# A change to a kernel

A Trainium2 kernel in raw Bass. Each change is traced through the code before it is run; then its result is given, and at the end why.

## The inputs

From the reference program:

~~~python
D_MODEL = 1024
BATCH = 1
SEQ = 512
DEPTH = 1
CHUNK = 64
Q_BLOCK = 128
EPS = 1e-6
DN_HEADS = 8
DN_DK = 128
DN_DV = 128
DN_CONV = 4
MLA_HEADS = 8
MLA_NOPE = 128
MLA_ROPE = 64
MLA_DV = 128
MLA_KV_RANK = 256
ROPE_THETA = 10000.0
D_FF = 2816
FFN_CONV = 3
DN_QK = DN_HEADS * DN_DK
DN_V = DN_HEADS * DN_DV
MLA_QD = MLA_HEADS * (MLA_NOPE + MLA_ROPE)
MLA_VD = MLA_HEADS * MLA_DV
IN_SPLITS = (DN_QK, DN_QK, DN_V, DN_V, DN_HEADS, DN_HEADS, MLA_QD, MLA_KV_RANK, MLA_ROPE, D_MODEL, D_MODEL)
D_IN = DN_QK * 2 + DN_V * 2 + DN_HEADS * 2 + MLA_QD + MLA_KV_RANK + MLA_ROPE + 2 * D_MODEL
PLE_DIM = 256
BRANCH_WIDTH = D_MODEL // 2
N_BRANCH = 4
SG_BLOCK = 128
SG_GROUPS = 4
SG_WIDTH = BRANCH_WIDTH
GLA_HEADS = 4
GLA_DK = 64
GLA_DV = BRANCH_WIDTH // GLA_HEADS
GLA_RANK = 16
GLA_TAU = 16.0
ATT_HEADS = 8
ATT_HD = BRANCH_WIDTH // ATT_HEADS
ATT_BAND = 9
MAX_REL = 256
REL_TABLE = CHUNK + MAX_REL
CONV_WIDTH = BRANCH_WIDTH
CONV_K = 31
D_FF_2 = 4 * D_MODEL
def setup_inputs(seed=0):
    out = dict(first_inputs(seed))
    for name, value in second_inputs(seed + 1).items():
        if name != "x":
            out[name + "_2"] = value
    return out
def setup_inputs(seed=0):
    import zlib
    import numpy as np
    out = dict(_drawn_inputs(seed))
    spreads = {}
    factors = {'norm1_w': 8.0,
     'dn_norm_w': 8.0,
     'mla_kv_norm_w': 8.0,
     'mla_w_uk': 3.143,
     'mla_q_norm_w': 8.0,
     'mla_k_norm_w': 8.0,
     'norm2_w': 7.398,
     'ffn_conv_b': 26.603,
     'sg_ln_g_2': 35.832,
     'sg_ln_b_2': 64.0,
     'gla_b_a_2': 16.563,
     'gla_norm_g_2': 31.984,
     'conv_dw_b_2': 70.896,
     'conv_ln_g_2': 200.0,
     'conv_ln_b_2': 200.0,
     'b_gate_2': 51.735,
     'norm3_g_2': 200.0,
     'b_ple_gate_2': 200.0,
     'norm1_g_2': 5.079,
     'sg_b_2': 25.296,
     'gla_w_a2_2': 4.927,
     'att_rel_bias_2': 31.533,
     'norm2_g_2': 8.0,
     'p_2': 8.0,
     'w_ple_gate_2': 8.0,
     'w_ple_2': 8.0}
    for name, (base, spread) in spreads.items():
        noise = np.random.default_rng([zlib.crc32(name.encode()), seed]).standard_normal(out[name].shape)
        drawn = base * np.exp(spread * noise) if base else spread * noise
        out[name] = __import__('jax').numpy.asarray(drawn.astype(out[name].dtype))
    for name, factor in factors.items():
        out[name] = (out[name] * factor).astype(out[name].dtype)
    return out
~~~

## The kernel

This version passes the check below. Parts that the changes do not touch are left out, as marked.

~~~python
from contextlib import ExitStack
import numpy as np
import concourse.bass as bass
from concourse import mybir
P = 128
S = 512
NT = 57
F32 = mybir.dt.float32
I32 = mybir.dt.int32
F32R = mybir.dt.float32r
ALU = mybir.AluOpType
ACT = mybir.ActivationFunctionType
AX = mybir.AxisListType.X
EPS = 1e-6
C_ID, C_ONE, C_P, C_HS, C_NA, C_NB, C_AM, C_LV, C_SEL, C_COL = 0, 128, 256, 384, 640, 768, 896, 960, 1728, 2752
NCONST = C_COL + 16
K_EPS, K_QB, K_INV, K_ONE, K_HPI, K_ZERO = 0, 1, 2, 3, 4, 5
# ... lines 18 to 46 left out
class Queue:
    def __init__(self, sem):
        self.sem, self.n, self.items, self.seen = sem, 0, [], {}
    def wait(self, after):
        for t in flat(after):
            if self.seen.get(id(t[0]), 0) < t[1]:
                self.seen[id(t[0])] = t[1]
                self.items.append(("w", t))
    def do(self, fn, after=(), sig=True):
        self.wait(after)
        if sig:
            self.n += 1
        self.items.append(("i", fn, self.sem if sig else None, 1))
        return (self.sem, self.n) if sig else None
    def dma(self, out, in_, ch, after=()):
        self.wait(after)
        ch.n += 16
        self.items.append(("i", lambda e: e.dma_start(out, in_), ch.sem, 16))
        return (ch.sem, ch.n)
    def play(self, eng):
        for it in self.items:
# ... lines 68 to 86 left out
        self.bufs, self.free, self.at = bufs, [None] * len(bufs), 0
        self.held = [False] * len(bufs)
    def get(self):
        n = len(self.bufs)
        i = next(j % n for j in range(self.at, self.at + n) if not self.held[j % n])
        self.at = i + 1
        self.held[i] = True
        return i, self.bufs[i], self.free[i]
    def put(self, i, tok):
        self.free[i] = tok
        self.held[i] = False
# ... lines 98 to 110 left out
def run(*gens):
    for g in gens:
        for _ in g:
            pass
def weave(main, side, n_main, n_side):
    live = [True, True]
    acc = 0.0
    while live[0] or live[1]:
        if live[0]:
            try:
                next(main)
            except StopIteration:
                live[0] = False
        acc += n_side / n_main
        while live[1] and (acc >= 1 or not live[0]):
            acc -= 1
            try:
                next(side)
            except StopIteration:
                live[1] = False
class Pair:
    def __init__(self, hi, lo):
        self.hi, self.lo = hi, lo
        self.tok = [None] * len(hi)
# ... lines 135 to 138 left out
        self.sp, self.ac, self.low_queue = sp, ac, low_queue
# ... lines 140 to 142 left out
        split, kk, n, parts = self.order[self.nd]
        i, buf, fr = self.raw.get()
# ... lines 145 to 150 left out
        split, kk, n, parts = self.order[self.ns]
# ... lines 152 to 164 left out
        for _ in range(min(3, len(self.order or ()))):
            self.load()
        for _ in range(min(2, len(self.order or ()))):
            self.part()
    def get(self, split, kk, n, parts):
        k = self.k
        self.k += 1
        self.seen.append((split, kk, n, parts))
        if self.order is None or len(self.order) <= k:
            self.order = self.seen
        while self.nd <= k:
            self.load()
        while self.ns <= k:
            self.part()
        while self.nd < min(k + 5, len(self.order)) and not all(self.raw.held):
            self.load()
        while self.ns < min(k + 3, self.nd) and not (self.order[self.ns][0] and all(self.high.held)):
            self.part()
        return self.parted.pop(k) if split else self.loaded.pop(k)
def build(nc, D, out, order):
    ctx = ExitStack()
    with ctx:
# ... lines 187 to 190 left out
        CST = sb("cst", [P, NCONST])
# ... lines 192 to 194 left out
        HHI = sb("hhi", [P, 8, S], F32R)
        HLO = sb("hlo", [P, 8, S], F32R)
# ... lines 197 to 199 left out
        MOD = sb("mod", [P, 64])
        SM = sb("small", [P, 512])
# ... lines 202 to 208 left out
        A = over("arena", 0, NT, F32)
        def pair(name, hi, lo):
            ts_ = [[], []]
            for j, runs in enumerate((hi, lo)):
                for a, n in runs:
                    t = over(f"{name}{j}_{a}", a, n, F32R)
                    ts_[j] += [t[:, i, :] for i in range(n)]
            return Pair(*ts_)
        PS = [ctx.enter_context(nc.psum_tensor(f"ps{i}", [P, S], F32)) for i in range(8)]
        pe, ve, ac, po, sp = (Queue(sem(f"s_{n}")) for n in ("pe", "ve", "ac", "po", "sp"))
        nch = [0]
        def channel():
            nch[0] += 1
            return Channel(sem(f"dma{nch[0]}"))
        ident = CST[:, C_ID:C_ID + P]
        ones = CST[:, C_ONE:C_ONE + P]
        def kcol(k, n=P):
            return CST[0:n, C_COL + k:C_COL + k + 1]
        PL = Ring([PS[i] for i in range(3)])
        PA = Ring([PS[i] for i in range(3, 8)])
        SR = Ring([SCR[:, i, :] for i in range(NSC)])
        low_share = [3]
        W = Weights(order, [RAW[:, i, :] for i in range(3)], [channel() for _ in range(3)],
                    [WHI[:, i, :] for i in range(3)], [WLO[:, i, :] for i in range(3)], sp, ac,
                    lambda k: po if k % low_share[0] == 0 else ve)
        HP = Pair([HHI[:, i, :] for i in range(8)], [HLO[:, i, :] for i in range(8)])
        def mm(o, l, r, start, stop, after=(), sig=False):
            return pe.do(lambda e: e.matmul(o, l, r, start=start, stop=stop), after, sig)
        def tr(o, i, after=(), sig=False, n=P):
            return pe.do(lambda e: e.transpose(o, i, CST[0:n, C_ID:C_ID + n]), after, sig)
        def act(o, i, f, after=(), bias=0.0, scale=1.0, accum=None):
            kw = {} if accum is None else {"accum_out": accum}
            return ac.do(lambda e: e.activation(o, i, f, bias=bias, scale=scale, **kw), after)
        def tt(q, o, a, b, op, after=()):
            return q.do(lambda e: e.tensor_tensor(o, a, b, op), after)
        def ts(q, o, a, s1, s2, op0, op1=None, after=()):
            if op1 is None:
                return q.do(lambda e: e.tensor_scalar(o, a, s1, None, op0), after)
            return q.do(lambda e: e.tensor_scalar(o, a, s1, s2, op0, op1), after)
        def stt(o, a, s, b, op0, op1, after=()):
            return ve.do(lambda e: e.scalar_tensor_tensor(out=o, in0=a, scalar=s, in1=b, op0=op0, op1=op1), after)
        def cp(q, o, i, after=()):
            return q.do(lambda e: e.tensor_copy(o, i), after)
        def ms(q, o, v, after=()):
            return q.do(lambda e: e.memset(o, v), after)
        def now():
            return [(q.sem, q.n) for q in (pe, ve, ac, po)]
        def split(pr, k, val, after, q):
            t1 = act(pr.hi[k], val, ACT.Copy, after)
            t2 = tt(q, pr.lo[k], val, pr.hi[k].bitcast(F32), ALU.subtract, [t1, after])
            pr.tok[k] = [t1, t2]
            return t2
        def rows(w, k0, kn, c0, n):
            return w[k0 * P:(k0 + kn) * P, c0:c0 + n].rearrange("(k p) n -> p k n", p=P)
        def mm3(o, wh, wl, xh, xl, start, stop, after=(), sig=False):
# ... lines 264 to 271 left out
        def linear(w, kn, c0, ncol, X, evac, m0=0, r0=0, parts=None, wide=1, fresh=False):
# ... lines 273 to 321 left out
        def rinv(srcs, dim, out_, ofree, bias=None, lhs=None):
            bi, bk, fr = PA.get()
            for n, (src, stok) in enumerate(srcs):
                si, sc, sf = SR.get()
                t = act(sc, src, ACT.Square, [stok, sf])
                l = ones if lhs is None or lhs[n] is None else lhs[n]
                t = mm(bk[:, :], l, sc, n == 0, n == len(srcs) - 1, [t, fr if n == 0 else None], sig=True)
                SR.put(si, t)
            t1 = act(out_, bk[:, :], ACT.Ln, [t, ofree], bias=kcol(K_EPS), scale=1.0 / dim)
            PA.put(bi, t1)
            return act(out_, out_, ACT.Exp, t1, scale=-0.5, bias=0.0 if bias is None else bias)
        class Squares:
            def __init__(self, tile, free):
                self.tile, self.tok, self.free = tile, None, free
            def add(self, src, after, q):
                if self.tok is None:
                    self.tok = act(self.tile, src, ACT.Square, [after, self.free])
                    return
                si, sc, sf = SR.get()
                t = act(sc, src, ACT.Square, [after, sf])
                self.tok = tt(q, self.tile, self.tile, sc, ALU.add, [t, self.tok])
                SR.put(si, self.tok)
            def rinv(self, dim, out_, ofree):
                bi, bk, fr = PA.get()
                t = mm(bk[:, :], ones, self.tile, True, True, [self.tok, fr], True)
                t1 = act(out_, bk[:, :], ACT.Ln, [t, ofree], bias=kcol(K_EPS), scale=1.0 / dim)
                PA.put(bi, t1)
                return act(out_, out_, ACT.Exp, t1, scale=-0.5)
# ... lines 350 to 354 left out
        ADA0 = [A[:, 21 + 16 * i:37 + 16 * i, :].rearrange("p (k a) n -> p k (a n)", k=8) for i in range(2)]
        ada_in = []
# ... lines 357 to 406 left out
        SC = MOD[:, 48:56]
        bi, bk, fr = PA.get()
        t = tr(bk[:, 0:8], CROW, [t_c, t_cst], True, n=8)
        t_sc = act(SC, bk[:, 0:8], ACT.Silu, t)
# ... lines 411 to 413 left out
        x_tok = [None] * 8
        sq = Squares(A[:, 56, :], None)
# ... lines 416 to 424 left out
        t_spill = ac.dma(D["xs1"].rearrange("k p n -> p k n"), A[:, 8:16, :], chs1, x_tok)
        t_cols = []
        bi, bk, fr = PA.get()
# ... lines 428 to 431 left out
        bi, bk, fr = PA.get()
        t = tr(bk[:, 0:P], ROW[4], [fr], True)
        t_cols.append(cp(ve, COL[:, 4, :], bk[:, 0:P], t))
        PA.put(bi, t_cols[-1])
        t_rowfree = t
        def col(name, j=0, n=P):
            g, r = colpos[name]
            return COL[0:n, g, r + j:r + j + 1]
        def cols(name, n):
            g, r = colpos[name]
            return COL[:, g, r:r + n]
# ... lines 443 to 468 stand in the diff
            g0, r0 = colpos["b_ada"]
            t = tt(ve, o, bk[:, 0:8], COL[:, g0, r0 + part * 8:r0 + part * 8 + 8], ALU.add, [t, t_cols])
            PA.put(bi, t)
            if part in (1, 4):
                nm = "n1" if part == 1 else "n2"
                t = stt(o, o, 1.0, cols(nm, 8), ALU.add, ALU.mult, t)
            mod_tok[part] = t
        def modcol(part, k):
# ... lines 477 to 487 stand in the diff
            si, ri, sf = SR.get()
            t_r = sq_.rinv(dim, ri, sf)
            for k in range(len(src)):
                s2, sc, sf2 = SR.get()
                t = valf(k, sc, src[k], ri, [t_r, stok[k], sf2])
                SR.put(s2, split(pr, k, sc, [t, free], ve if k % 2 else po))
            SR.put(si, t)
        def modulated(shift, scale):
            def f(k, sc, src, ri, after):
                t = tt(po if k % 2 else ve, sc, src, ri, ALU.mult, after)
                return act(sc, sc, ACT.Identity, [t, mod_tok[shift], mod_tok[scale]], bias=modcol(shift, k),
                           scale=modcol(scale, k))
            return f
        def gained(name):
            def f(k, sc, src, ri, after):
                return stt(sc, src, col(name, k), ri, ALU.mult, ALU.mult, after)
            return f
        normed(XT, x_tok, sq, 1024, modulated(0, 1), HP, None)
        t_xfree = [(ve.sem, ve.n), t_spill, t_rowfree, t_x0free, t_adafree]
        w_in = D["w_in"][0]
        QB, KB, VB = 0, 8, 16
        qkv_tok = [None] * 24
        def dn_evac(c):
            def f(m, bk, t):
                dst = A[:, c, :]
                si, sc, sf = SR.get()
                t0 = act(sc, bk[:, :], ACT.Copy, [t, sf, t_cols], scale=col("dnc", 3 * 24 + c))
                for j in (2, 1, 0):
                    s = 3 - j
                    t0 = stt(sc[:, s:S], bk[:, 0:S - s], col("dnc", j * 24 + c), sc[:, s:S], ALU.mult, ALU.add, t0)
                qkv_tok[c] = act(dst, sc, ACT.Silu, [t0, t_xfree])
                SR.put(si, qkv_tok[c])
                return t0
            return f
        def qkv(*more):
            for h in range(8):
                for b in range(3):
# ... lines 525 to 531 stand in the diff
        t_alog = po.dma(SM[0:8, 0:1], D["dn_a_log"].rearrange("z (h o) -> (z h) o", o=1), chd)
        t_alog = po.dma(SM[0:8, 1:2], D["dn_dt_bias"].rearrange("z (h o) -> (z h) o", o=1), chd)
        t_ea = act(SM[0:8, 2:3], SM[0:8, 0:1], ACT.Exp, t_alog)
        t_ea = ts(ve, SM[0:8, 2:3], SM[0:8, 2:3], -1.0, None, ALU.mult, after=t_ea)
# ... lines 536 to 544 left out
        run(linear(w_in, 8, 0, 256, HP, ab_evac, fresh=True, parts=lambda g: (
            [(rows(w_in, 0, 8, 4096, 32), 0), (rows(w_in, 0, 8, 4104, 96), 32)] if g == 0 else
            [(rows(w_in, 0, 8, 0, P), 0)])))
# ... lines 548 to 560 left out
        more = chain(*(ada(p_) for p_ in (2, 3, 4, 5)))
        first = qkv(more)
        for _ in range(5):
# ... lines 564 to 566 left out
        bi, bk, fr = PA.get()
        for j, (src, tk) in enumerate(((BT, t_bt), (GC, t_gc), (DG, t_dg))):
# ... lines 569 to 575 left out
        def b4(x):
            return x.rearrange("p (b c) -> p b c", b=4)
# ... lines 578 to 696 left out
        def prep_pairs():
            for h in range(0, 8, 2):
                yield from both(prep(h, 0), prep(h + 1, 1))
        ON = [A[:, 42 + h, :] for h in range(8)]
        QR = [A[:, 50 + j, :] for j in range(4)]
        CKV = [A[:, 54 + j, :] for j in range(2)]
# ... lines 703 to 705 left out
        MR = MC + 256
        GD = MR + 64
        qn_tok, qr_tok, ck_tok, kr_tok = [None] * 8, [None] * 4, [None] * 2, [None]
# ... lines 709 to 714 left out
        def rope_evac(j):
            def f(m, bk, t):
                qr_tok[j] = act(QR[j], bk[:, :], ACT.Copy, [t, t_xfree])
                return qr_tok[j]
            return f
        def small_proj():
            for j in range(4):
                yield from linear(w_in, 8, 0, P, HP, rope_evac(j),
                                  parts=lambda g: [(rows(w_in, 0, 8, MQ + (2 * j + e) * 192 + 128, 64), 64 * e)
                                                   for e in range(2)])
# ... lines 725 to 731 stand in the diff
        O3 = A[:, QB:QB + 8, :]
        o_tok = []
        rec_end = []
        def recur():
            s_tok = [t_s0] * 8
            vn_free = [t_s0, t_s0]
            for n in range(8):
                pr, r = n // 2, n % 2
# ... lines 740 to 773 left out
                to = act(O3[:, :, n * 64:n * 64 + 64], obk[:, :].rearrange("p (h c) -> p h c", h=8), ACT.Copy, t_o)
                PA.put(ob, to)
                o_tok.append(to)
                yield
            rec_end.append([new, t])
        def mla_proj():
            for j in range(4):
                def nope(m, bk, t):
                    qn_tok[2 * j + m] = act(ON[2 * j + m], bk[:, :], ACT.Copy, [t, prep_all])
# ... lines 783 to 789 stand in the diff
        CS, SN = A[:, 21, :], A[:, 22, :]
        V3 = A[:, 8:16, :].rearrange("p (b a) n -> p b (a n)", b=4)
        PR = Ring([A[:, 24 + i, :] for i in range(2)])
        PT = Ring([A[:, 26 + i, :] for i in range(3)])
        MX = Ring([SM[:, 256 + 4 * i:260 + 4 * i] for i in range(8)])
        chp = channel()
        POSI = A[:, 23, :].bitcast(I32)
        t = ac.dma(POSI, spread(D["positions"][0, :], 0, P), chp, rec_end)
        t = cp(ve, CS, POSI, [t, rec_end])
        t = ts(ve, CS, CS, kcol(K_INV), None, ALU.mult, after=[t, t_cst])
# ... lines 800 to 809 left out
        si, sc, sf = SR.get()
# ... lines 811 to 814 left out
        t_rope = [t_cs, t_sn]
        def rope(x, xt):
            bi, bk, fr = PA.get()
            t = mm(bk[:, :], CST[:, C_P:C_P + P], x, True, True, [xt, fr], True)
            si, sc, sf = SR.get()
            t1 = tt(ve, sc, bk[:, :], SN, ALU.mult, [t, sf, t_rope])
            PA.put(bi, t1)
            t2 = tt(po, x, x, CS, ALU.mult, [t, t_rope])
            t3 = tt(po, x, x, sc, ALU.add, [t1, t2])
            SR.put(si, t3)
            return t3
        def hs(e):
            return CST[:, C_HS + e * P:C_HS + e * P + P]
        v_tok = []
# ... lines 829 to 836 stand in the diff
            yield
            for n in range(2):
                i, buf, v, wt = W.get(False, 2, S, [(rows(D["mla_w_uv"][0], 0, 2, n * S, S), 0)])
                for b in range(4):
                    bi, bk, fr = PA.get()
                    for k in range(2):
                        t = mm(bk[:, :], CKV[k][:, b * P:(b + 1) * P], v[:, k, :], k == 0, k == 1,
                               [wt, fr, ck_tok[k]], sig=(k == 1))
                    v_tok.append(cp(ve, V3[:, b, n * S:(n + 1) * S], bk[:, :], [t, rec_end]))
# ... lines 846 to 853 left out
            SQ = [KN[0], KN[1], A[:, 26, :]]
            t = rec_end
            for j in range(4):
                st = [act(SQ[n], x, ACT.Square, [xt, t]) for n, (x, xt) in enumerate(
# ... lines 858 to 861 left out
                for e, (bi, bk, fr) in enumerate(banks):
                    mm(bk[:, :], ones, SQ[e], True, False, [st, fr])
                    tm = mm(bk[:, :], hs(e), SQ[2], False, True, (), True)
                    t_r = act(SQ[e], bk[:, :], ACT.Ln, tm, bias=kcol(K_EPS), scale=1.0 / 192)
# ... lines 866 to 880 left out
        def probs(src, L, scale, after, done, free):
            mi, mx, mf = MX.get()
            t = ve.do(lambda e: e.tensor_reduce(mx[:, 0:1], src, AX, ALU.max), [after, mf, free])
            t = ts(ve, mx[:, 1:2], mx[:, 0:1], -scale, None, ALU.mult, after=t)
            pi, pr, pf = PR.get()
# ... lines 886 to 888 left out
        def turned(state, L, free):
            mi, mx, pi, pr, t_e = state
# ... lines 891 to 903 left out
        def mla_head(h):
            e = h % 2
            rs = slice(64 * e, 64 * e + 64)
            wi, buf, v, wt = W.get(False, 2, P, [(rows(D["mla_w_uk"][0], 0, 2, h * P, P), 0)])
            bi, bk, fr = PA.get()
            for k in range(2):
# ... lines 910 to 922 stand in the diff
            PA.put(bi, t_kn)
            t_kz = tt(ve, KZ[e][rs], KR[rs], ri[rs], ALU.mult, [t_r, kq["r"], kz_free[e], kq["z"]])
            SR.put(si, t_kz)
            yield
            ob, obk, ofr = PA.get()
            def scores(i):
                L = (i + 1) * P
# ... lines 930 to 935 left out
            t_s, st = scores(0)
            yield
            for i in range(4):
                L = (i + 1) * P
# ... lines 940 to 943 left out
                ti, pt, t_p = turned(st, L, rec_end)
                st = ahead
# ... lines 946 to 957 left out
        on_tok = [None] * 8
        def o_norms():
            for g in range(0, 8, 2):
                got = []
                for h in (g, g + 1):
                    si, ri, sf = SR.get()
                    got.append((si, ri, act(ri, A[:, QB + h, :], ACT.Square, [o_tok, sf])))
                yield
                for h, (si, ri, t) in zip((g, g + 1), got):
                    o = A[:, QB + h, :]
                    bi, bk, fr = PA.get()
                    t = mm(bk[:, :], ones, ri, True, True, [t, fr], True)
                    t = act(ri, bk[:, :], ACT.Ln, t, bias=kcol(K_EPS), scale=1.0 / 128)
                    PA.put(bi, t)
# ... lines 972 to 993 stand in the diff
        def split_o():
            h_read = (pe.sem, pe.n)
            for k in range(8):
                split(HP, k, A[:, QB + k, :], [on_tok[k], h_read], po if k % 2 else ve)
                yield
        norms_done = []
        def norms_then():
            yield from mla_norms()
            norms_done.append(1)
            lent = [SR.get() for _ in range(2)]
            PR.bufs += [x[1] for x in lent]
            PR.free += [x[2] for x in lent]
            PR.held += [False] * 2
            yield from mla_heads()
            for n, x in enumerate(lent):
# ... lines 1009 to 1021 stand in the diff
            split(OBP, k, ON[k], [ob_tok[k], att_end, HP.tok], po if k % 2 else ve)
        XR = [A[:, 42 + i, :] for i in range(8)]
        chr1 = channel()
        t = ac.dma(A[:, 42:50, :], D["xs1"].rearrange("k p n -> p k n"), chr1, [t_spill, OBP.tok])
        x_tok = [t] * 8
        def yb_evac(m, bk, t):
            t1 = tt(ve, GM[m], bk[:, :], GM[m], ALU.mult, [t, gm_tok[m]])
            t2 = tt(po, MIX[m], MIX[m], GM[m], ALU.add, [t1, mix_tok[m]])
            mix_tok[m] = split(HP, m, MIX[m], [t2, ya_read], po if m % 2 else ve)
# ... lines 1031 to 1039 left out
        sq = Squares(A[:, 56, :], now())
# ... lines 1041 to 1044 left out
        def ffn1():
            held = {}
            def ea(m, bk, t):
                si, sc, sf = SR.get()
                t0 = act(sc, bk[:, :], ACT.Identity, [t, sf], scale=col("fc", 2 * 22 + m), bias=col("fb", m))
                for s in (1, 2):
                    t0 = stt(sc[:, s:S], bk[:, 0:S - s], col("fc", (2 - s) * 22 + m), sc[:, s:S], ALU.mult, ALU.add, t0)
# ... lines 1052 to 1065 left out
        sq = Squares(A[:, 56, :], now())
# ... lines 1067 to 1070 left out
        t_spill = ac.dma(D["xs2"].rearrange("k p n -> p k n"), A[:, 42:50, :], chs2, [x_tok, now()])
# ... lines 1072 to 1077 left out
        YDP = pair("yd", [(17, 4)], [(21, 4)])
# ... lines 1079 to 1081 left out
        YD = [A[:, 13 + i, :] for i in range(4)]
# ... lines 1083 to 1137 left out
        def sv_norm(b):
            v, t0 = A[:, 25 + b, :], sv_tok[b]
            st = SM[:, 300 + 16 * b:316 + 16 * b]
# ... lines 1141 to 1151 left out
        def spatial():
# ... lines 1153 to 1159 left out
            for g in range(4):
# ... lines 1161 to 1164 left out
                si, sc, sf = SR.get()
                t = tt(ve, b4(sc), b4(bk[:, :]), spread(A[:, 33, g * P:(g + 1) * P], 1, 4), ALU.add, [t, sf, t_sg])
                PA.put(bi, t)
                t = tt(po, YA[g], YA[g], sc, ALU.mult, [t, y_tok[0][g]])
# ... lines 1169 to 1177 stand in the diff
                    return sg[m][2]
                def br(m, bk, t):
                    si, sc, tk = sg[m]
                    if first:
                        mg_tok[m] = tt(ve, MG[m], bk[:, :], sc, ALU.mult, [t, tk, end3])
                        SR.put(si, mg_tok[m])
                        return mg_tok[m]
                    t1 = tt(ve, sc, bk[:, :], sc, ALU.mult, [t, tk])
                    mg_tok[m] = tt(po, MG[m], MG[m], sc, ALU.add, [t1, mg_tok[m]])
# ... lines 1187 to 1193 stand in the diff
        EXT = A[0:8, 36:38, :].rearrange("p a n -> p (a n)")
        che = channel()
        t = ms(po, EXT[:, 0:64], 0.0, end4)
        t1 = ac.dma(EXT[:, 64:384], D["att_rel_bias_2"][0], che, end4)
        t = ts(ve, EXT[:, 384:704], EXT[:, 64:384], 0.0, EXT[:, 383:384], ALU.mult, ALU.add, after=[t1, t])
        t_ext = ac.dma(D["ext"], EXT[:, 0:704], che, t)
        AQT = [A[:, 46 + i, :] for i in range(4)]
        AKZ = [A[:, i, :] for i in (8, 9, 10, 11, 12, 25, 26, 27)]
        VZ = A[:, 28:34, :].rearrange("p a n -> p (a n)").rearrange("p (b j c) -> p b j c", b=4, j=4)
# ... lines 1203 to 1212 left out
        def av_evac(b, bk, t):
            src = bk[:, :].rearrange("p (j e c) -> p j e c", j=4, e=2)
            t1 = cp(ve, VZ[:, b, :, 0:64], src[:, :, 0, :], [t, end4])
            t2 = cp(ve, VZ[:, b, :, 128:192], src[:, :, 1, :], [t, t_vz])
# ... lines 1217 to 1244 left out
        PR = Ring([A[:, i, :] for i in (36, 37, 55, 56)])
        PT = Ring([A[:, 13 + i, :] for i in range(4)])
        PR.free = [t_ext, t_ext, end4, end4]
        WB = Ring([A[:, 34 + i, :] for i in range(2)])
# ... lines 1249 to 1256 left out
        def att_pairs():
            wb = {}
            def scores(j, i):
                L = (i + 1) * P
# ... lines 1261 to 1281 left out
            for n, (j, i) in enumerate(todo):
                L = (i + 1) * P
# ... lines 1284 to 1306 left out
        end5 = now()
        YCP = pair("yc", [(29, 4)], [(33, 4)])
# ... lines 1309 to 1318 left out
        def gla():
# ... lines 1320 to 1378 left out
            RI = [CUM[0], CUM[1]] + [KDZ[r].rearrange("p a b d -> p (a b d)")[:, 0:S] for r in range(2)]
            yield
            for h in range(4):
                bi, bk, fr = PA.get()
                t = mm(bk[:, :], ones, RI[h], True, True, [sq_tok[h], fr], True)
                t = act(RI[h], bk[:, :], ACT.Ln, t, bias=kcol(K_EPS), scale=1.0 / 128)
                PA.put(bi, t)
                t = act(RI[h], RI[h], ACT.Exp, t, scale=-0.5)
                t = stt(RI[h], O2[:, h, :], col("glag", h), RI[h], ALU.mult, ALU.mult, t)
                t = tt(po, YB[h], YB[h], RI[h], ALU.mult, [t, y_tok[1][h]])
# ... lines 1389 to 1483 stand in the diff
        @block.sync
        def _(eng):
            sp.play(eng)
        @block.gpsimd
        def _(eng):
            po.play(eng)
        @block.scalar
        def _(eng):
            ac.play(eng)
        @block.vector
        def _(eng):
            ve.play(eng)
        @block.tensor
        def _(eng):
# ... lines 1498 to 1504 left out
def kernel(**inputs):
    import numpy as _np
    import concourse.bacc as _bacc
    from concourse import mybir as _mybir
    from concourse.bass_utils import run_bass_kernel_spmd as _run
    nc = _bacc.Bacc("TRN2", target_bir_lowering=False, num_devices=1)
    arrays, args = {}, {}
    for name in _INS + ["consts"]:
        a = constants() if name == "consts" else _np.ascontiguousarray(inputs[name])
# ... lines 1514 to 1520 stand in the diff
    build(nc, args, out, order)
    r = _run(nc, [arrays], core_ids=[0])
    return r.results[0]["out_0_dram"]
~~~

## The check

Each version is built for the chip and then run in the instruction-level simulator with its race detector on. The run must end, and the outputs must be finite and agree with the reference within bounds. A version can fail by a data race, a semaphore race, a deadlock, NaN or inf, wrong values, a read of memory that it has not written, or a refusal by the build. The simulator fills memory that was never written with NaN and refuses most reads of bytes that still belong to an earlier tile. The race detector takes semaphore waits and drains, with what follows from them, as order. Queue order serves between TensorE's matmuls and transposes, except in the row-tile case below; on another engine it does not order a compute instruction's write after an earlier compute instruction's read, whatever the distance. It also counts as data races, when nothing orders them, two engines on one PSUM bank and 32-partition quadrant, reads included; two matmuls from different row tiles of one tiling mode into one bank and quadrant; and two Pool instructions in which different Q7 cores both read or both write the same 16 partitions, the cores being counted from each operand's start partition. A wait on an engine's compute instruction covers its earlier compute instructions. Most reads of SBUF or PSUM bytes last written under another tensor's name are refused, padding included.

## Change 1, to the kernel above

~~~diff
--- before.py
+++ after.py
@@ -443,26 +443,36 @@
         def chain(*gens):
             for g in gens:
                 yield from g
-        ACC = A[:, 53:55, :].rearrange("p a n -> p (a n)")
-        acc_free = [None]
-        def ada_add(k, w_, after, acc_tok):
-            if k == 0:
-                return ts(ve, ACC, w_, SC[:, 0:1], None, ALU.mult, after=[after, t_sc, acc_free[0]])
-            return stt(ACC, w_, SC[:, k:k + 1], ACC, ALU.mult, ALU.add, [after, acc_tok])
-        def ada_sum(part, t_acc):
+        def paced(gen, more):
+            for _ in gen:
+                next(more, None)
+                yield
+        def ada_add(k, acc, w_, after):
+            for n, (i, buf, fr) in enumerate(acc["bufs"]):
+                v = w_[:, n * S:(n + 1) * S]
+                if k == 0:
+                    acc["tok"][n] = ts(ve, buf, v, SC[:, 0:1], None, ALU.mult, after=[after, t_sc, fr])
+                else:
+                    acc["tok"][n] = stt(buf, v, SC[:, k:k + 1], buf, ALU.mult, ALU.add, [after, acc["tok"][n]])
+            return acc["tok"]
+        def ada_sum(part, acc):
             bi, bk, fr = PA.get()
             for c in range(8):
-                t = mm(bk[:, c:c + 1], ACC[:, c * P:(c + 1) * P], ones[:, 0:1], True, True, [t_acc, fr], sig=(c == 7))
-            acc_free[0] = t
+                buf = acc["bufs"][c // 4][1]
+                t = mm(bk[:, c:c + 1], buf[:, c % 4 * P:c % 4 * P + P], ones[:, 0:1], True, True, [acc["tok"], fr],
+                       sig=(c == 7))
+            for i, buf, fr in acc["bufs"]:
+                SR.put(i, t)
             ada_end(part, bi, bk, t)
         def ada(part):
-            t = None
+            acc = {"bufs": [SR.get(), SR.get()], "tok": [None] * 2}
             for k in range(8):
                 i, buf, v, wt = W.get(False, 1, 1024, [(rows(D["w_ada"][0], k, 1, part * 1024, 1024), 0)])
-                t = ada_add(k, v[:, 0, :], wt, t)
+                t = ada_add(k, acc, v[:, 0, :], wt)
                 W.raw.put(i, t)
-                yield
-            ada_sum(part, t)
+                if k < 7:
+                    yield
+            ada_sum(part, acc)
             yield
         def ada_end(part, bi, bk, t):
             o = MOD[:, part * 8:part * 8 + 8]
@@ -477,11 +487,11 @@
             return MOD[:, part * 8 + k:part * 8 + k + 1]
         W.prime()
         def ada_first(part):
-            t = None
+            acc = {"bufs": [SR.get(), SR.get()], "tok": [None] * 2}
             for k in range(8):
-                t = ada_add(k, ADA0[part][:, k, :], ada_in[part][k // 4], t)
-            ada_sum(part, t)
-            return t
+                t = ada_add(k, acc, ADA0[part][:, k, :], ada_in[part][k // 4])
+            ada_sum(part, acc)
+            return list(t)
         ada_first(0)
         t_adafree = ada_first(1)
         def normed(src, stok, sq_, dim, valf, pr, free):
@@ -525,7 +535,7 @@
                     c = 8 * b + h
                     if c:
                         yield from linear(w_in, 8, c * P, P, HP, dn_evac(c))
-                    for _ in range(2 if more and h >= 2 else 0):
+                    if more and h >= 2:
                         next(more[0], None)
         GC, BT, DG, RM, TMPA, TMPB = (A[0:8, i, :] for i in (48, 49, 36, 37, 38, 39))
         chd = channel()
@@ -725,7 +735,7 @@
             yield from linear(w_in, 8, MC, 256, HP, ck_evac)
             yield from linear(w_in, 8, 0, P, HP, kr_evac,
                               parts=lambda g: [(rows(w_in, 0, 8, MR, 64), 64 * e) for e in range(2)])
-        weave(chain(first, more, small_proj()), prep_pairs(), 31, 100)
+        weave(chain(first, paced(small_proj(), more)), prep_pairs(), 31, 100)
         ST = A[:, 36:38, :].rearrange("p a (h d) -> p (a h) d", d=P)
         VN = [A[:, 38 + 2 * r:40 + 2 * r, :].rearrange("p a (h d) -> p (a h) d", d=P) for r in range(2)]
         t_s0 = ms(po, A[:, 36:42, :], 0.0, [wk_free, prep_all])
@@ -783,7 +793,8 @@
                     return qn_tok[2 * j + m]
                 for e in range(2):
                     yield from linear(w_in, 8, MQ + (2 * j + e) * 192, P, HP, nope, m0=e)
-        weave(mla_proj(), recur(), 8, 16)
+        weave(paced(mla_proj(), more), recur(), 8, 16)
+        run(more)
         KN = [A[:, 16 + j, :] for j in range(2)]
         KZ = [A[:, 18 + j, :] for j in range(2)]
         KQ = A[:, 20, :]
@@ -829,8 +840,17 @@
         kq = {}
         kz_free, kn_free = [None, None], [None, None]
         def mla_norms():
-            si, ri, sf = SR.get()
-            t_r = rinv([(CKV[j], ck_tok[j]) for j in range(2)], 256, ri, sf)
+            got = [SR.get() for _ in range(2)]
+            st = [act(got[j][1], CKV[j], ACT.Square, [ck_tok[j], got[j][2]]) for j in range(2)]
+            yield
+            bi, bk, fr = PA.get()
+            for j in range(2):
+                t = mm(bk[:, :], ones, got[j][1], j == 0, j == 1, [st, fr], True)
+            SR.put(got[1][0], t)
+            si, ri, sf = got[0]
+            t = act(ri, bk[:, :], ACT.Ln, t, bias=kcol(K_EPS), scale=1.0 / 256)
+            PA.put(bi, t)
+            t_r = act(ri, ri, ACT.Exp, t, scale=-0.5)
             for j in range(2):
                 ck_tok[j] = stt(CKV[j], CKV[j], col("kv", j), ri, ALU.mult, ALU.mult, [t_r, ck_tok[j]])
             SR.put(si, ck_tok[1])
@@ -910,13 +930,12 @@
                 t = mm(bk[:, :], v[:, k, :], CKV[k], k == 0, k == 1, [wt, fr, ck_tok[k]], sig=(k == 1))
             W.raw.put(wi, t)
             si, ri, sf = SR.get()
-            s2, sc, sf2 = SR.get()
+            t1 = act(ri, bk[:, :], ACT.Square, [t, sf])
+            yield
             b2, bk2, fr2 = PA.get()
-            t1 = act(sc, bk[:, :], ACT.Square, [t, sf2])
-            mm(bk2[:, :], ones, sc, True, False, [t1, fr2])
+            mm(bk2[:, :], ones, ri, True, False, [t1, fr2])
             t1 = mm(bk2[:, :], hs(0), KQ, False, True, [kq["q"]], True)
-            SR.put(s2, t1)
-            t_r = act(ri, bk2[:, :], ACT.Ln, [t1, sf], bias=kcol(K_EPS), scale=1.0 / 192)
+            t_r = act(ri, bk2[:, :], ACT.Ln, t1, bias=kcol(K_EPS), scale=1.0 / 192)
             PA.put(b2, t_r)
             t_r = act(ri, ri, ACT.Exp, t_r, scale=-0.5)
             t_kn = stt(KN[e], bk[:, :], col("kn"), ri, ALU.mult, ALU.mult, [t_r, t, kn_free[e], rec_end])
@@ -972,22 +991,29 @@
                     t = act(ri, ri, ACT.Exp, t, scale=-0.5)
                     on_tok[h] = tt(ve if h % 2 else po, o, o, ri, ALU.mult, [t, o_tok])
                     SR.put(si, on_tok[h])
-        def z_evac(m, bk, t):
-            si, sc, sf = SR.get()
-            tz = act(sc, bk[:, :], ACT.Silu, [t, sf])
-            o = A[:, QB + m, :]
-            on_tok[m] = stt(o, o, col("dn"), sc, ALU.mult, ALU.mult, [on_tok[m], tz])
-            SR.put(si, on_tok[m])
-            return tz
         MIX = [A[:, 30 + i, :] for i in range(8)]
         GM = [A[:, i, :] for i in (38, 39, 40, 41, 29, 23, 21, 22)]
         mix_tok, gm_tok = [None] * 8, [None] * 8
         def ga_evac(m, bk, t):
-            mix_tok[m] = act(MIX[m], bk[:, :], ACT.Sigmoid, [t, rec_end])
+            mix_tok[m] = cp(ve, MIX[m], bk[:, :], [t, rec_end, mix_tok[m]])
             return mix_tok[m]
         def gb_evac(m, bk, t):
-            gm_tok[m] = act(GM[m], bk[:, :], ACT.Sigmoid, [t, rec_end, t_rope, kq["r"], qr_tok])
+            gm_tok[m] = cp(ve, GM[m], bk[:, :], [t, rec_end, t_rope, kq["r"], qr_tok])
             return gm_tok[m]
+        def z_gate():
+            zt = [act(MIX[m], MIX[m], ACT.Silu, mix_tok[m]) for m in range(8)]
+            for m in range(8):
+                o = A[:, QB + m, :]
+                on_tok[m] = stt(o, o, col("dn"), MIX[m], ALU.mult, ALU.mult, [on_tok[m], zt[m]])
+                mix_tok[m] = on_tok[m]
+            yield
+        def gates():
+            for m in range(8):
+                mix_tok[m] = act(MIX[m], MIX[m], ACT.Sigmoid, mix_tok[m])
+            yield
+            for m in range(8):
+                gm_tok[m] = act(GM[m], GM[m], ACT.Sigmoid, gm_tok[m])
+            yield
         def ya_evac(m, bk, t):
             mix_tok[m] = tt(ve, MIX[m], bk[:, :], MIX[m], ALU.mult, [t, mix_tok[m]])
             return mix_tok[m]
@@ -1009,13 +1035,15 @@
                 SR.put(x[0], PR.free[2 + n])
         def beside():
             yield from o_norms()
-            yield from linear(w_in, 8, 3072, 1024, HP, z_evac, wide=2)
-            yield from linear(w_in, 8, GD, 1024, HP, ga_evac, wide=2)
+            yield from linear(w_in, 8, 3072, 1024, HP, ga_evac)
+            yield from z_gate()
+            yield from linear(w_in, 8, GD, 1024, HP, ga_evac)
             assert norms_done
-            yield from linear(w_in, 8, GD + 1024, 1024, HP, gb_evac, wide=2)
+            yield from linear(w_in, 8, GD + 1024, 1024, HP, gb_evac)
+            yield from gates()
             yield from split_o()
             yield from linear(D["w_out_dn"][0], 8, 0, 1024, HP, ya_evac)
-        weave(norms_then(), beside(), 64, 32)
+        weave(norms_then(), beside(), 70, 45)
         OBP = pair("ob", [(0, 8)], [(8, 8)])
         att_end = now()
         for k in range(8):
@@ -1169,9 +1197,9 @@
                 SR.put(si, t)
                 split(YAP, g, YA[g], [t, end3], ve)
             yield
-        def merge(n, Y, first):
+        def merge(n, Y, first, lag=False):
+            sg = {}
             for g in range(4):
-                sg = {}
                 def gate(m, bk, t):
                     si, sc, sf = SR.get()
                     sg[m] = (si, sc, act(sc, bk[:, :], ACT.Sigmoid, [t, sf], bias=col("bg", n * 8 + m)))
@@ -1187,7 +1215,12 @@
                     SR.put(si, mg_tok[m])
                     return t1
                 yield from linear(D["w_gate_2"][0, n], 8, g * 256, 256, HP, gate, m0=2 * g)
-                yield from linear(D["w_branch_2"][0, n], 4, g * 256, 256, Y, br, m0=2 * g)
+                if not lag:
+                    yield from linear(D["w_branch_2"][0, n], 4, g * 256, 256, Y, br, m0=2 * g)
+                elif g:
+                    yield from linear(D["w_branch_2"][0, n], 4, (g - 1) * 256, 256, Y, br, m0=2 * g - 2)
+            if lag:
+                yield from linear(D["w_branch_2"][0, n], 4, 768, 256, Y, br, m0=6)
         weave(chain(conv_proj(), linear_tok(w2, SV, HP, sv_evac), sv_norms(),
                     linear(w2, 8, SU, 512, HP, su_evac), spatial(), merge(0, YAP, True)), conv(), 1, 1)
         end4 = now()
@@ -1389,95 +1422,131 @@
                 split(YDP, h, YB[h], [t, end5], ve)
                 if h % 2:
                     yield
-        weave(merge(2, YCP, False), gla(), 12, 24)
+        PP = pair("pp", [(14, 2)], [(16, 1), (37, 1)])
+        chq, chl = channel(), channel()
+        pl_tok = []
+        def ple():
+            got = [SR.get() for _ in range(2)]
+            p_ = D["p_2"].rearrange("y z (b p) d -> p (y z b) d", p=P)
+            t_p = [ac.dma(buf.rearrange("p (c d) -> p c d", c=2), p_[:, 2 * n:2 * n + 2], chq, [fr, end5])
+                   for n, (i, buf, fr) in enumerate(got)]
+            yield
+            for k in range(2):
+                bi, bk, fr = PA.get()
+                for b in range(4):
+                    o = (b % 2) * 256 + k * P
+                    t = tr(bk[:, b * P:(b + 1) * P], got[b // 2][1][:, o:o + P], [t_p, fr], True)
+                si, sc, sf = SR.get()
+                t1 = cp(ve, sc, bk[:, :], [t, sf])
+                PA.put(bi, t1)
+                SR.put(si, split(PP, k, sc, [t1, end5], ve))
+            for i, buf, fr in got:
+                SR.put(i, t)
+            yield
+            def pl_evac(m, bk, t):
+                si, sc, sf = SR.get()
+                t = act(sc, bk[:, :], ACT.Copy, [t, sf])
+                pl_tok.append(ac.dma(D["pls"][m], sc, chl, t))
+                SR.put(si, pl_tok[-1])
+                return t
+            yield from linear(D["w_ple_2"][0], 2, 0, 1024, PP, pl_evac)
+        weave(chain(merge(2, YCP, False), ple()), gla(), 18, 24)
         XR = [A[:, 42 + i, :] for i in range(8)]
         chr2 = channel()
         t = ac.dma(A[:, 42:50, :], D["xs2"].rearrange("k p n -> p k n"), chr2, [t_spill, now()])
         x_tok = [t] * 8
-        run(merge(1, YDP, False))
+        run(merge(1, YDP, False, lag=True))
         g_read = (pe.sem, pe.n)
         for k in range(8):
             split(HP, k, MG[k], [mg_tok[k], g_read], po if k % 2 else ve)
-        def add_evac(sq_=None):
+        def gain_split(pr, k, name, after):
+            t1 = act(pr.hi[k], XR[k], ACT.Copy, after, scale=col(name, k))
+            t2 = stt(pr.lo[k], XR[k], col(name, k), pr.hi[k].bitcast(F32), ALU.mult, ALU.subtract, [t1, after])
+            pr.tok[k] = [t1, t2]
+        def add_evac(sq_=None, pr=None, name=None, free=None):
             def f(m, bk, t):
-                x_tok[m] = tt(ve, XR[m], bk[:, :], XR[m], ALU.add, [t, x_tok[m]])
+                t = x_tok[m] = tt(ve, XR[m], bk[:, :], XR[m], ALU.add, [t, x_tok[m]])
+                if pr:
+                    gain_split(pr, m, name, [t, free])
                 if sq_:
-                    sq_.add(XR[m], x_tok[m], po)
-                return x_tok[m]
+                    sq_.add(XR[m], t, po)
+                if pr:
+                    x_tok[m] = [t, pr.tok[m]]
+                return t
             return f
-        sq = Squares(A[:, 56, :], now())
-        run(linear(D["w_out_2"][0], 8, 0, 1024, HP, add_evac(sq), fresh=True))
+        H2 = pair("h2", [(32, 8)], [(40, 2), (50, 6)])
+        merged = now()
+        sq = Squares(A[:, 56, :], merged)
+        run(linear(D["w_out_2"][0], 8, 0, 1024, HP, add_evac(sq, H2, "m2", merged), fresh=True))
         end6 = now()
-        normed(XR, x_tok, sq, 1024, gained("m2"), HP, end6)
-        F2 = [pair("fa", [(0, 8)], [(8, 8)]), pair("fb", [(16, 8)], [(24, 8)]),
-              pair("fc", [(32, 8)], [(40, 2), (50, 6)])]
-        f_read = [end6] * 3
-        sq3 = Squares(A[:, 56, :], now())
+        F2 = [pair("fa", [(0, 8)], [(8, 8)]), pair("fb", [(16, 8)], [(24, 8)]), HP]
+        f_read, f2_read = [end6] * 3, [None]
+        ri2 = SR.get()
+        t_ri2 = sq.rinv(1024, ri2[1], ri2[2])
+        sq3 = Squares(A[:, 56, :], t_ri2)
         def up(p):
             X = F2[p % 3]
             def f2_evac(m, bk, t):
                 si, sc, sf = SR.get()
-                t1 = act(sc, bk[:, :], ACT.Relu, [t, sf])
+                t0 = tt(ve, sc, bk[:, :], ri2[1], ALU.mult, [t, sf, t_ri2])
+                f2_read[0] = t0
+                t1 = act(sc, sc, ACT.Relu, t0)
                 t2 = tt(ve if m % 2 else po, sc, sc, sc, ALU.mult, t1)
                 SR.put(si, split(X, m, sc, [t2, f_read[p % 3]], po if m % 2 else ve))
-                return t1
-            yield from linear(D["w_ff1_2"][0], 8, p * 1024, 1024, HP, f2_evac, fresh=p == 0)
+                return t0
+            yield from linear(D["w_ff1_2"][0], 8, p * 1024, 1024, H2, f2_evac, fresh=p == 0)
         def down(p):
-            yield from linear(D["w_ff2_2"][0], 8, 0, 1024, F2[p % 3], add_evac(sq3 if p == 3 else None), r0=8 * p)
+            yield from linear(D["w_ff2_2"][0], 8, 0, 1024, F2[p % 3], add_evac(*((sq3, HP, "m3", f_read[2]) if p == 3 else ())), r0=8 * p)
             f_read[p % 3] = (pe.sem, pe.n)
         run(up(0), up(1), down(0), up(2), down(1), up(3), down(2))
-        chq = channel()
-        end7 = now()
-        P0 = A[:, 16:18, :].rearrange("p a (c d) -> p (a c) d", c=2)
-        t_p = ac.dma(P0, D["p_2"].rearrange("y z (b p) d -> p (y z b) d", p=P), chq, end7)
         run(down(3))
-        PP = pair("pp", [(18, 2)], [(20, 2)])
-        for k in range(2):
+        PG = [A[:, 24 + i, :] for i in range(8)]
+        t_pg = ac.dma(A[:, 24:32, :], D["pls"].rearrange("k p n -> p k n"), channel(), [pl_tok, f_read[1]])
+        SR.put(ri2[0], f2_read[0])
+        ri3 = SR.get()
+        t_ri3 = sq3.rinv(1024, ri3[1], ri3[2])
+        end9 = now()
+        sq4 = Squares(A[:, 56, :], t_ri3)
+        FN = [A[:, i, :] for i in range(8)]
+        OUT = A[:, 8:16, :].rearrange("p (b a) n -> p b (a n)", b=4)
+        f_tok, out_tok = [None] * 8, []
+        def turn(m):
             bi, bk, fr = PA.get()
             for b in range(4):
-                t = tr(bk[:, b * P:(b + 1) * P], P0[:, b, k * P:(k + 1) * P], [t_p, fr], True)
-            si, sc, sf = SR.get()
-            t = cp(ve, sc, bk[:, :], [t, sf])
+                t = tr(bk[:, b * P:(b + 1) * P], FN[m][:, b * P:(b + 1) * P], [f_tok[m], fr], True)
+            o = OUT[:, :, m * P:(m + 1) * P]
+            t = cp(ve, o, b4(bk[:, :]), [t, end9]) if m % 2 else act(o, b4(bk[:, :]), ACT.Copy, [t, end9])
             PA.put(bi, t)
-            SR.put(si, split(PP, k, sc, [t, end7], ve))
-        PG = [A[:, 24 + i, :] for i in range(8)]
-        pg_tok = [None] * 8
-        def pl_evac(m, bk, t):
-            pg_tok[m] = act(PG[m], bk[:, :], ACT.Copy, [t, end7])
-            return pg_tok[m]
-        run(linear(D["w_ple_2"][0], 2, 0, 1024, PP, pl_evac))
-        end8 = now()
-        normed(XR, x_tok, sq3, 1024, gained("m3"), HP, end8)
-        sq4 = Squares(A[:, 56, :], now())
+            out_tok.append(t)
         def pg_evac(m, bk, t):
             si, sc, sf = SR.get()
-            t0 = act(sc, bk[:, :], ACT.Sigmoid, [t, sf], bias=col("bp", m))
-            t1 = tt(ve, sc, sc, PG[m], ALU.mult, [t0, pg_tok[m]])
+            t0 = tt(ve, sc, bk[:, :], ri3[1], ALU.mult, [t, sf, t_ri3])
+            t1 = act(sc, sc, ACT.Sigmoid, t0, bias=col("bp", m))
+            t1 = tt(po, sc, sc, PG[m], ALU.mult, [t1, t_pg])
             x_tok[m] = tt(ve, XR[m], XR[m], sc, ALU.add, [t1, x_tok[m]])
             SR.put(si, x_tok[m])
+            f_tok[m] = act(FN[m], XR[m], ACT.Copy, [x_tok[m], end9], scale=col("mf", m))
             sq4.add(XR[m], x_tok[m], po)
+            if m >= 2:
+                turn(m - 2)
             return t0
         run(linear(D["w_ple_gate_2"][0], 8, 0, 1024, HP, pg_evac, fresh=True))
-        si, ri, sf = SR.get()
-        t_r = sq4.rinv(1024, ri, sf)
-        end9 = now()
-        FN = [A[:, i, :] for i in range(8)]
-        f_tok = [stt(FN[k], XR[k], col("mf", k), ri, ALU.mult, ALU.mult, [t_r, x_tok[k], end9]) for k in range(8)]
-        SR.put(si, f_tok[7])
-        OUT = A[:, 8:16, :].rearrange("p (b a) n -> p b (a n)", b=4)
+        turn(6)
+        turn(7)
+        bi, bk, fr = PA.get()
+        for b in range(4):
+            t = mm(bk[:, b:b + 1], A[:, 56, b * P:(b + 1) * P], ones[:, 0:1], True, True, [sq4.tok, fr], True)
+        RT = SM[:, 420:424]
+        t = act(RT, bk[:, 0:4], ACT.Ln, t, bias=kcol(K_EPS), scale=1.0 / 1024)
+        t_r = act(RT, RT, ACT.Exp, t, scale=-0.5)
         cho = channel()
         for b in range(4):
-            tk = []
-            for g in range(2):
-                bi, bk, fr = PA.get()
-                for j in range(4):
-                    k = 4 * g + j
-                    t = tr(bk[:, j * P:(j + 1) * P], FN[k][:, b * P:(b + 1) * P], [f_tok[k], fr], True)
-                tk.append((cp(ve, OUT[:, b, g * S:(g + 1) * S], bk[:, :], [t, end9]) if g == 0 else
-                           act(OUT[:, b, g * S:(g + 1) * S], bk[:, :], ACT.Copy, [t, end9])))
-                PA.put(bi, tk[-1])
-            t_out = sp.dma(out[0, b * P:(b + 1) * P, :], OUT[:, b, :], cho, tk)
-        sp.wait([t_out, t_spill, t_ext])
+            if b % 2:
+                t = act(OUT[:, b, :], OUT[:, b, :], ACT.Copy, [t_r, out_tok], scale=RT[:, b:b + 1])
+            else:
+                t = ts(ve, OUT[:, b, :], OUT[:, b, :], RT[:, b:b + 1], None, ALU.mult, after=[t_r, out_tok])
+            t_out = sp.dma(out[0, b * P:(b + 1) * P, :], OUT[:, b, :], cho, t)
+        sp.wait([t_out, t_spill, t_ext, pl_tok])
         if order is None:
             return W.seen
         block = ctx.enter_context(nc.Block())
@@ -1514,7 +1583,7 @@
         arrays[f"in_{name}_dram"] = a
         args[name] = nc.dram_tensor(f"in_{name}_dram", a.shape, _mybir.dt.from_np(a.dtype), kind="ExternalInput").ap()
     args["ext"] = nc.dram_tensor("ext_dram", (8, 704), F32).ap()
-    for name in ("xs1", "xs2"):
+    for name in ("xs1", "xs2", "pls"):
         args[name] = nc.dram_tensor(name + "_dram", (8, P, S), F32).ap()
     out = nc.dram_tensor("out_0_dram", (1, S, 1024), F32, kind="ExternalOutput").ap()
     order = build(_bacc.Bacc("TRN2", target_bir_lowering=False, num_devices=1), args, out, None)
~~~

### Trace

1. Hunks in order.
 - Ada: the `ACC` slot pair 53:55 becomes two `SR` slots per part, the yields change, and `ada_first` returns a list.
 - `qkv`: one `next(more)` per column block. `small_proj` and `mla_proj` are wrapped in `paced`, and `run(more)` follows.
 - `mla_norms` is written out with two `SR` slots. `mla_head` squares into `ri`.
 - z goes through `MIX`; the gates are copied first, then activated.
 - `merge` gains `lag`, and `sg` moves out of the loop.
 - `ple` is new: pair `pp` at slots 14, 15, 16, 37, channels `chq` and `chl`, DRAM `pls`.
 - Tail: `gain_split`, pair `h2` (32-39, 40, 41, 50-55), `HP` as the third FFN pair, `ri2`/`ri3` applied after the matmul, `turn` on the fly, `RT` in SM[420:424].

2. Ada list aliasing. `ada_add` returns `acc["tok"]`, a mutable list, and `W.raw.put(i, t)` stores that list. Can a load then wait for something too early or never emitted? At k=0 both entries are set by `ts`; at k=3 the list holds the two k=3 tokens. `wait` reads the list when the reload is emitted, so it sees tokens of instructions already emitted, at or after the real reader. Emission order is a topological order over the queues, so no cycle arises. `ada_sum` lets PE wait on both tokens, reads columns 0-3 from buffer 0 and 4-7 from buffer 1, and frees both on the last matmul's token. Closed.

3. Ada count. Each part yields 7 times plus the final one, 8 steps, so 32 in all. `qkv` takes 18, the paced streams take more, and `run(more)` drains the rest before the second normalisation. Slots held across a weave are two; NSC is in a left-out line, so whether the ring suffices cannot be formed.

4. Attention norms. In `mla_norms` the second matmul token frees `got[1]`, and Ln overwrites `got[0]` after that same token. In `mla_head`, Square writes `ri` after `[t, sf]`, `mm(bk2, ones, ri)` waits t1, and Ln into `ri` waits the later matmul, which covers the earlier one. Both are ordered.

5. z and gates. `ga_evac` first writes `MIX[m]` after `rec_end`. `z_gate` makes Silu wait `mix_tok[m]`, then `stt` reads it and sets `mix_tok[m] = on_tok[m]`. The second `ga_evac` waits that, so the overwrite follows the read. `gates` waits each copy. `assert norms_done` is reached only after o_norms, two 1024-wide linears and `z_gate`, at 45/70 steps per main step; `mla_norms` ends well earlier, as far as the printed lines show.

6. `merge` with lag. For g=0 gates 0,1 are kept; for g=1 gates 2,3, then branch 0,1 puts two back; the last call covers m0=6. `sg` is keyed by m, so all eight pairs match, with four slots held at most.

7. `ple` load. `t_p` is built as two `ac.dma(..., chq, [fr, end5])`. `Queue.dma` gives tokens (chq,16) and (chq,32). Nothing between the two DMAs waits on the first, so both are in flight. The first `tr` has `after=[t_p, fr]`; `wait` walks the flattened list, and with `seen` at 0 emits wait chq>=16 and then chq>=32. Which increments meet the 16? The Trainium skill's DMA page says a DMA's 16 is up to sixteen separate +1 writes by independent engines, and that when two DMAs in flight share a semaphore a wait for the first multiple can pass on the second's increments. So eight from each can meet wait 16. The following wait for 32 keeps the data safe, but the wait at 16 is still one that different increments can meet.

8. `ple` store: is there a harmful case too? `pl_evac` runs m=0..7 with `pl_tok.append(ac.dma(D["pls"][m], sc, chl, t))`, tokens 16, 32, ..., 128. Each waits only its own act `t`, never the previous store. Then `SR.put(si, pl_tok[-1])` makes the next user of that slot wait chl>=16*(m+1). For m=0 that is 16, while store 1 (and perhaps store 2) has been issued. Store 1's increments can complete that 16 while part of store 0 still reads `sc`; the new writer then overwrites bytes being read. No later full-count wait guards that reuse. The later `t_pg` list ends in 128 and is sound for the data at its end.

9. Is this a pattern the older code avoids? Printed lines: `t_alog` on `chd` keeps only the second token, `cho` waits only `t_out`, and the weights get one channel per raw slot. `che` chains its second DMA through ve after the first. So the printed passing code never waits on a middle value of a channel with two DMAs in flight; `ada_in` lies in left-out lines.

10. `pp` placement. Slots 14-16 were `PT` and 37 was `PR` in the attention part; writes wait `end5`. What gla places there is in left-out lines.

11. `h2`. `gain_split` writes 32-41 and 50-55 after `merged = now()`, which follows the MG splits; XR stays at 42-49, the sum at 56. `fa` 0-15 and `fb` 16-31 do not meet it. `HP` is rewritten in up(2) after `end6`, and in down(3) after `f_read[2]`, evaluated once down(2) is done.

12. XR in place. The next `tt` on XR must follow Square's reads: ve has waited `t_ri2` (or `t_ri3`), which depends on the whole sum. The hi/lo reads are in `x_tok[m] = [t, pr.tok[m]]`. Ordered.

13. Tail numbers. rinv is per token, so scaling after the matmul and before Relu or Sigmoid is equal to scaling the input; `po` gets only SBUF operands in `t1 = tt(po, sc, sc, PG[m], ...)`. `PG` loads after `f_read[1]`. `FN` and `OUT` wait `end9`. `RT` is made by Ln and Exp from per-partition sums with A[:,56] as stationary operand, four columns, and OUT rows scale by column b. Legal and equal.

14. Weighing. The arithmetic and slot orders visible close. What does not close is the shared semaphores: `chq` waited at 16 with two loads in flight, and `chl` waited at middle multiples with up to eight stores in flight. The load wait comes first in the program. It holds on every schedule where the second load is issued before the first has fully landed, and nothing prevents that. The scratch reuse of step 8 has the same root. The forecast is a semaphore race, with some doubt on whether the detector treats DMAs of one issuing queue as ordered.

Verdict before the run: it fails with a semaphore race (chance of passing: 27 in 100).

### Result

The version failed with a semaphore race.

~~~text
SemaphoreRace: PE (I-16240) waits for semaphore $126 dma22 >= 16, which can be met by Activation (I-3965) (incremented it to 16) and also by Activation (I-3967) (incremented it to 32): on hardware the wait may pass after either.
~~~

## Trying a fix

Step 7 found it: dma22 is `chq`, I-16240 the PE wait at 16, I-3965 and I-3967 the two loads reaching 16 and 32. PE must wait only for the second token. Step 8's `chl` has the same slip; one channel per store keeps the stores overlapping.

~~~diff
--- before.py
+++ after.py
@@ -1424,5 +1424,5 @@
                     yield
         PP = pair("pp", [(14, 2)], [(16, 1), (37, 1)])
-        chq, chl = channel(), channel()
+        chq = channel()
         pl_tok = []
         def ple():
@@ -1436,5 +1436,5 @@
                 for b in range(4):
                     o = (b % 2) * 256 + k * P
-                    t = tr(bk[:, b * P:(b + 1) * P], got[b // 2][1][:, o:o + P], [t_p, fr], True)
+                    t = tr(bk[:, b * P:(b + 1) * P], got[b // 2][1][:, o:o + P], [t_p[1], fr], True)
                 si, sc, sf = SR.get()
                 t1 = cp(ve, sc, bk[:, :], [t, sf])
@@ -1447,5 +1447,5 @@
                 si, sc, sf = SR.get()
                 t = act(sc, bk[:, :], ACT.Copy, [t, sf])
-                pl_tok.append(ac.dma(D["pls"][m], sc, chl, t))
+                pl_tok.append(ac.dma(D["pls"][m], sc, channel(), t))
                 SR.put(si, pl_tok[-1])
                 return t
~~~

A wait for 32 on `chq` needs all increments of both loads, and nothing later adds to it. Each store now has its own semaphore, so a slot's 16 can come from that store alone, and `t_pg` waits for all eight. Seven more semaphores are needed; with dma22 at 126 they likely fit. The larger doubt is a hidden second fault, above all the `pp` slots beside the left-out gla lines. A pass is the likelier outcome. Chance of passing: 71 in 100.

The patched version passed the check.

It was not run on a chip. The patch cures the fault: PE waits only for the full count of both loads, and each store counts alone. For the loads it only drops the wait at 16, since the wait for 32 already stood before the first transpose. All overlaps and the rest of the change stay, at the cost of seven more semaphores. No run tested the store edit alone, so the run does not prove that it was needed.

## Why change 1 failed

For a wait for at least a count that DMA increments are to meet, an increment that it did not count is safe only if ordered after the wait or after the counted increments; the second load's were neither. Before the change `chq` carried one load, and no `pls` stores existed.

On a chip the reported wait does no harm by itself: in the emitted order the wait for 32 follows before any transpose. The `chl` waits have no such later wait, so a scratch slot could be rewritten while its store still reads it, by the DMA page's arithmetic; not run.

The trace in hindsight. Step 7 holds and decides the case. The message reports only the wait of step 7; the patched version also removes the pattern of step 8, which no run showed by itself. Step 14's doubt about DMAs of one issuing queue is settled for these two loads: the checker does not take their increments as ordered.

Steps 3, 5, 9 and 10 rested partly on left-out lines; the pass of the patched version shows no second fault there.

To carry over. When a change lets several DMAs raise one semaphore, check every token that is waited on: each increment that it does not count must be ordered after that wait or after the increments that it counts. Otherwise wait only for the full count, or give each its own semaphore.
